# A change to a kernel

A Trainium2 kernel in Tile. Each change is traced through the code before it is run; then its result is given, and at the end why.

## The inputs

From the reference program:

~~~python
D_MODEL = 4096
BATCH = 1
SEQ = 256
DEPTH = 1
CHUNK = 64
LEFT_CHUNKS = 8
BAND = LEFT_CHUNKS + 1
ATT_WIDTH = D_MODEL // 2
CONV_WIDTH = D_MODEL - ATT_WIDTH
N_HEADS = 16
HEAD_DIM = ATT_WIDTH // N_HEADS
MAX_REL = 256
CONV_K = 31
PLE_DIM = 256
EPS = 1e-6
NEG_INF = -1e30
IN_COLS = 4 * ATT_WIDTH + 3 * CONV_WIDTH
kernel_name = "hymba_chunked_attn_conformer_conv_block"
_drawn_inputs = setup_inputs
def setup_inputs(seed: int = 0) -> dict:
    key = jax.random.key(seed)
    ks = jax.random.split(key, 20)
    n = jax.random.normal
    f = jnp.float32
    return {
        "x": n(ks[0], (BATCH, SEQ, D_MODEL), f),
        "p": n(ks[1], (DEPTH, BATCH, SEQ, PLE_DIM), f),
        "norm_in_g": 1.0 + 0.05 * n(ks[2], (DEPTH, D_MODEL), f),
        "w_in": n(ks[3], (DEPTH, D_MODEL, IN_COLS), f) * D_MODEL ** -0.5,
        "rel_table": 0.1 * n(ks[4], (DEPTH, N_HEADS, 2 * MAX_REL + 1), f),
        "w_dw": n(ks[5], (DEPTH, CONV_K, CONV_WIDTH), f) * CONV_K ** -0.5,
        "b_dw": 0.02 * n(ks[6], (DEPTH, CONV_WIDTH), f),
        "conv_ln_g": 1.0 + 0.05 * n(ks[7], (DEPTH, CONV_WIDTH), f),
        "conv_ln_b": 0.02 * n(ks[8], (DEPTH, CONV_WIDTH), f),
        "w_pw": n(ks[9], (DEPTH, CONV_WIDTH, CONV_WIDTH), f) * CONV_WIDTH ** -0.5,
        "b_pw": 0.02 * n(ks[10], (DEPTH, CONV_WIDTH), f),
        "attn_out_g": 1.0 + 0.05 * n(ks[11], (DEPTH, ATT_WIDTH), f),
        "conv_out_g": 1.0 + 0.05 * n(ks[12], (DEPTH, CONV_WIDTH), f),
        "w_out": n(ks[13], (DEPTH, D_MODEL, D_MODEL), f) * D_MODEL ** -0.5,
        "ple_norm_g": 1.0 + 0.05 * n(ks[14], (DEPTH, D_MODEL), f),
        "w_ple_gate": n(ks[15], (DEPTH, D_MODEL, D_MODEL), f) * D_MODEL ** -0.5,
        "b_ple_gate": 0.02 * n(ks[16], (DEPTH, D_MODEL), f),
        "w_ple": n(ks[17], (DEPTH, PLE_DIM, D_MODEL), f) * PLE_DIM ** -0.5,
        "final_g": 1.0 + 0.05 * n(ks[18], (D_MODEL,), f),
    }
def setup_inputs(seed=0):
    import zlib
    import numpy as np
    out = dict(_drawn_inputs(seed))
    spreads = {}
    factors = {'b_dw': 3.814,
     'conv_ln_g': 2.827,
     'conv_ln_b': 8.0,
     'b_pw': 5.087,
     'attn_out_g': 3.434,
     'conv_out_g': 3.451,
     'ple_norm_g': 27.21,
     'b_ple_gate': 64.0}
    for name, (base, spread) in spreads.items():
        noise = np.random.default_rng([zlib.crc32(name.encode()), seed]).standard_normal(out[name].shape)
        drawn = base * np.exp(spread * noise) if base else spread * noise
        out[name] = __import__('jax').numpy.asarray(drawn.astype(out[name].dtype))
    for name, factor in factors.items():
        out[name] = (out[name] * factor).astype(out[name].dtype)
    return out
~~~

## The kernel

This version passes the check below. Parts that the changes do not touch are left out, as marked.

~~~python
from collections import deque
from contextlib import ExitStack
from functools import partial
import concourse.bass as bass
import concourse.tile as tile
from concourse import mybir
from concourse.masks import make_identity
from concourse._compat import with_exitstack
F32 = mybir.dt.float32
F32R = mybir.dt.float32r
AF = mybir.ActivationFunctionType
ALU = mybir.AluOpType
AX = mybir.AxisListType
P = 128
NB = 512
KC = 2
FIRST = 2
WARM = 5
EPS = 1e-6
NEG = -1e30
@with_exitstack
def hybrid_block(
# ... lines 23 to 44 left out
):
    nc = tc.nc
    _, T, D = x.shape
    NH = T // P
    AW = attn_out_g.shape[1]
    CW = conv_out_g.shape[1]
    H = rel_table.shape[1]
    HD = AW // H
    TAPS = w_dw.shape[1]
    PAD = TAPS - 1
    PLE = p.shape[3]
    KD = D // P
    KCW = CW // P
    GH = NB // HD
    MAXR = (rel_table.shape[2] - 1) // 2
    assert HD == P and NH == 2
    cpool = ctx.enter_context(tc.tile_pool(name="cpool", bufs=1))
    big = ctx.enter_context(tc.tile_pool(name="big", bufs=12))
    act = ctx.enter_context(tc.tile_pool(name="act", bufs=8))
    wpool = ctx.enter_context(tc.tile_pool(name="wpool", bufs=5))
    ps_acc = ctx.enter_context(tc.tile_pool(name="ps_acc", bufs=4, space=bass.MemoryType.PSUM))
    ps_tmp = ctx.enter_context(tc.tile_pool(name="ps_tmp", bufs=4, space=bass.MemoryType.PSUM))
    first_scratch = ExitStack()
    spool = first_scratch.enter_context(tc.tile_pool(name="spool", bufs=2))
    def tmp_psum():
        return ps_tmp.tile([P, 512], F32, tag="tmp", name="tmp_ps")
    pin = tc.keep_in_program_order
    gin_rows = spool.tile([KD, P], F32, name="gin_rows", bufs=1)
    nc.sync.dma_start(gin_rows, norm_in_g[0].rearrange("(k q) -> k q", q=P))
    o_q, o_k, o_v, o_za = 0, AW, 2 * AW, 3 * AW
    o_a, o_g, o_zc = 4 * AW, 4 * AW + CW, 4 * AW + 2 * CW
    w_in0 = w_in[0]
    x_first = act.tile([P, NH, NB], F32, tag="act", name="xin")
    w_first = []
    for k in range(FIRST):
        t = wpool.tile([P, KC, NB], F32, tag="w", name="wt")
# ... lines 81 to 86 left out
    idle = spool.tile([P, NB], mybir.dt.bfloat16, name="idle", bufs=1)
    nc.vector.memset(idle, 0.0)
    idle_out = cpool.tile([P, 1], F32, name="idle_out")
    pin(nc.scalar.activation(idle_out, idle[:, :1], AF.Identity))
    idle_ps = tmp_psum()
    for _ in range(WARM):
        pin(nc.tensor.matmul(idle_ps, idle[:, :P], idle, start=True, stop=True))
    ident = cpool.tile([P, P], F32, name="ident")
    make_identity(nc, ident)
    mean_w = spool.tile([P, P], F32, name="mean_w", bufs=1)
    nc.gpsimd.memset(mean_w, 1.0 / CW)
    ones = spool.tile([P, P], F32, name="ones", bufs=1)
    nc.gpsimd.memset(ones, 1.0)
    mhalf = cpool.tile([P, NH], F32, name="mhalf")
    nc.gpsimd.memset(mhalf, -0.5)
    def rsqrt(dst, src, n):
        nc.vector.tensor_scalar(dst, src, 1.0 / n, EPS, ALU.mult, ALU.add)
        nc.gpsimd.tensor_tensor(dst, dst, mhalf[:, : dst.shape[1]], ALU.pow)
    gin_ps = tmp_psum()
    nc.tensor.transpose(gin_ps[:, :KD], gin_rows, ident[:KD, :KD])
    g_in = cpool.tile([P, KD], F32, name="g_in")
    pin(nc.vector.tensor_copy(g_in, gin_ps[:, :KD]))
    def big_tile():
        return big.tile([P, 4, 2, T], F32R, tag="big", name="big_t")
    def split_from_psum(dst, i, src, scale):
        hi, lo = dst[:, i, 0, :], dst[:, i, 1, :]
        return (
            nc.scalar.activation(hi, src, AF.Identity, scale=scale),
            nc.vector.scalar_tensor_tensor(
                lo, src, scale, hi.bitcast(F32), ALU.mult, ALU.subtract
            ),
        )
    def transposed(src, blocks, then=lambda ins: None):
        pt = tmp_psum()
        for i, b in enumerate(blocks):
            for h in range(NH):
                then(
                    nc.tensor.transpose(
                        pt[:, i * T + h * P : i * T + (h + 1) * P],
                        src[:, h, b * P : (b + 1) * P],
                        ident,
                    )
                )
        return [pt[:, i * T : (i + 1) * T] for i in range(len(blocks))]
    def transposed_split(src, dst, g, col0, **kw):
        for pair in range(2):
            blocks = (2 * pair, 2 * pair + 1)
            for b, pt in zip(blocks, transposed(src, blocks, **kw)):
                split_from_psum(dst, b, pt, g[:, col0 + b : col0 + b + 1])
    later = deque()
    def fill(n):
        for _ in range(min(n, len(later))):
            later.popleft()()
    def weight_parts(w, col, k0, kc, tiles=None):
        wt = wpool.tile([P, KC, NB], F32, tag="w", name="wt")
        nc.sync.dma_start(
            wt[:, :kc, :],
            w[k0 * P : (k0 + kc) * P, col : col + NB].rearrange("(k q) n -> q k n", q=P),
        )
        return parts_of(wt, kc, tiles)[0]
    def part_tiles():
        return [wpool.tile([P, KC, NB], F32R, tag=tag, name=tag, bufs=3) for tag in ("wh", "wl")]
    def parts_of(wt, kc, tiles=None):
        if tiles is None:
            tiles = part_tiles()
        wh, wl = tiles
        made = (
            nc.scalar.copy(wh[:, :kc, :], wt[:, :kc, :]),
            nc.vector.tensor_tensor(
                wl[:, :kc, :], wt[:, :kc, :], wh[:, :kc, :].bitcast(F32), ALU.subtract
            ),
        )
        return (wh, wl), made
    def accumulate(acc, h, lhs, kb, wh, wl, k, kblocks, kinds=range(3)):
        t, i = lhs[kb // 4], kb % 4
        xh = t[:, i, 0, h * P : (h + 1) * P]
        xl = t[:, i, 1, h * P : (h + 1) * P]
        for kind in kinds:
            a, b = ((xh, wh), (xl, wh), (xh, wl))[kind]
            nc.tensor.matmul(
                acc, a, b[:, k, :],
                start=kb == 0 and kind == 0, stop=kb == kblocks - 1 and kind == 2,
            )
    def product(w, col, lhs, kblocks, pool=None, tag="acc", ahead=None, lag=(), given=()):
        acc = [
            (pool or ps_acc).tile([P, NB], F32, tag=tag, name=f"acc{h}") for h in range(NH)
        ]
        starts = list(range(len(given))) + list(range(len(given), kblocks, KC))
        kept = starts[len(starts) - len(lag) :] if lag else []
        held = []
        for k0 in starts:
            kc = 1 if k0 < len(given) else min(KC, kblocks - k0)
            if k0 < len(given):
                wh, wl = given[k0]
                for kind in range(3):
                    for h in range(NH):
                        accumulate(acc[h], h, lhs, k0, wh, wl, 0, kblocks, (kind,))
                continue
            keep = k0 in kept
            wh, wl = weight_parts(w, col, k0, kc, lag[kept.index(k0)] if keep else None)
            if keep:
                held.append((k0, kc, wh, wl))
            for k in range(kc):
                for h in range(1 if keep else NH):
                    accumulate(acc[h], h, lhs, k0 + k, wh, wl, k, kblocks)
                if ahead and given and k0 + k == len(given):
                    ahead(k0)
            if ahead:
                ahead(k0 + kc)
            fill(2)
        def rest():
            for k0, kc, wh, wl in held:
                for k in range(kc):
                    accumulate(acc[1], 1, lhs, k0 + k, wh, wl, k, kblocks)
        return (acc, rest) if lag else acc
    def combine(dst, at, pts, g):
        s = spool.tile([P, NB], F32, tag="row", name="s_comb", bufs=3)
        a = spool.tile([P, NB], F32, tag="row", name="a_comb", bufs=3)
        nc.scalar.activation(a[:, :T], pts[0], AF.Identity, scale=g[:, :1])
        a00, a10 = a[:, :P], a[:, P:T]
        s3, s5, s2, s4 = (s[:, i * P : (i + 1) * P] for i in range(4))
        stt = nc.vector.scalar_tensor_tensor
        nc.vector.tensor_tensor(s3, a00, a10, ALU.subtract)
        stt(s5, pts[1][:, P:], g[:, 1:2], a10, ALU.mult, ALU.subtract)
        stt(s2, s5, -1.0, a00, ALU.mult, ALU.subtract)
        stt(s4, pts[1][:, :P], g[:, 1:2], s2, ALU.mult, ALU.add)
        hi, lo = dst[:, at : at + 2, 0, :], dst[:, at : at + 2, 1, :]
        src = s.rearrange("q (i t) -> q i t", t=T)
        nc.scalar.copy(hi, src)
        nc.vector.tensor_tensor(lo, src, hi.bitcast(F32), ALU.subtract)
    def pair_parts(src):
        tiles = [spool.tile([P, 2, NB], F32R, tag=tag, name=tag, bufs=2) for tag in ("uh", "ul")]
        return parts_of(src, 2, tiles)[0]
    def mixed_product(w, col, lhs, comb, order, after=None):
        c = [[ps_acc.tile([P, NB], F32, tag="acc", name=f"acc{h}{j}") for j in range(2)] for h in range(NH)]
        helper = {}
        begun, ends = set(), {}
        for n, (_, seven) in enumerate(order):
            for name in ("P1", "P5", "P6", "P7", "P2", "P3", "P4") if seven else ("P2", "P3", "P4", "X"):
                ends[name] = n
        banks = {"P2": c[0][0], "P3": c[0][1], "P4": c[1][0], "X": c[1][1]}
        made = []
        def add(name, x, w2, n, final):
            for kind, (a, b) in enumerate(((x[0], w2[0]), (x[1], w2[0]), (x[0], w2[1]))):
                made.append(
                    nc.tensor.matmul(
                        banks[name], a, b, start=name not in begun,
                        stop=final and ends[name] == n and kind == 2,
                    )
                )
                begun.add(name)
        def block(kb, h):
            t = lhs[kb // 4]
            return [t[:, kb % 4, q, h * P : (h + 1) * P] for q in range(2)]
        for n, (pair, seven) in enumerate(order):
            wts = []
            for k in range(2):
                wt = wpool.tile([P, 2, NB], F32, tag="w", name="wt")
                kb = 2 * pair + k
                nc.sync.dma_start(
                    wt,
                    w[kb * P : (kb + 1) * P, col : col + 2 * NB].rearrange("q (j n) -> q j n", n=NB),
                )
                wts.append(wt)
            if not seven:
                for k in range(2):
                    wh, wl = parts_of(wts[k], 2)[0]
                    for j in range(2):
                        for h in range(NH):
                            name = (("P2", "P3"), ("P4", "X"))[h][j]
                            add(name, block(2 * pair + k, h), (wh[:, j], wl[:, j]), n, k == 1)
                continue
            if not helper:
                for name in ("P1", "P5", "P7", "P6"):
                    helper[name] = ps_tmp.tile([P, NB], F32, tag="tmp", name=f"acc_{name}")
                banks.update(helper)
            w0, w1 = wts
            ua = spool.tile([P, 2, NB], F32, tag="u", name="ua")
            ub = spool.tile([P, 2, NB], F32, tag="u", name="ub")
            plus = partial(nc.vector.tensor_tensor, op=ALU.add)
            w0h, w0l = parts_of(w0, 1)[0]
            plus(ua[:, 0], w0[:, 0], w0[:, 1])
# ... lines 269 to 273 left out
            ubh, ubl = pair_parts(ub)
            first = len(made)
            def s_of(i):
                t, at = comb(pair)
                return [t[:, at + i // 2, q, (i % 2) * P : (i % 2 + 1) * P] for q in range(2)]
            k0, k1 = 2 * pair, 2 * pair + 1
            add("P1", block(k0, 0), (w0h[:, 0], w0l[:, 0]), n, True)
            add("P5", s_of(1), (uah[:, 0], ual[:, 0]), n, True)
            add("P7", s_of(0), (uah[:, 1], ual[:, 1]), n, True)
            add("P2", block(k1, 0), (w1h[:, 0], w1l[:, 0]), n, True)
            add("P3", s_of(3), (w1h[:, 1], w1l[:, 1]), n, True)
            add("P6", s_of(2), (ubh[:, 0], ubl[:, 0]), n, True)
            add("P4", block(k1, 1), (ubh[:, 1], ubl[:, 1]), n, True)
            if after is not None and len(begun) and first >= 0 and not getattr(add, "tied", False):
                tc.add_manual_dep(
                    made[first].ins, after.ins.name,
                    mybir.DependencyInfo(mybir.DependencyClass.NoSync, mybir.DependencyReason.DATA),
                    reason="transposes before helpers",
                )
                add.tied = True
        return c, helper
    def square_sum(dst, src):
        junk = spool.tile([P, NB], mybir.dt.bfloat16, tag="junk", name="junk")
        nc.scalar.activation(junk, src, AF.Square, accum_out=dst)
    def rstd_of(partial, n, name):
        r = cpool.tile([P, partial.shape[1]], F32, name=name)
        nc.vector.tensor_reduce(r, partial, AX.X, ALU.add)
        rsqrt(r, r, n)
        return r
    ssq_x = cpool.tile([P, NH, D // NB], F32, name="ssq_x")
    xT = []
    squares = [[partial(square_sum, ssq_x[:, h, :1], x_first[:, h, :]) for h in range(NH)]]
    def load_x(c):
        xin = act.tile([P, NH, NB], F32, tag="act", name="xin")
        loaded = nc.sync.dma_start(
            xin, x[0, :, c * NB : (c + 1) * NB].rearrange("(h q) n -> q h n", q=P)
        )
        xT.append(big_tile())
        if c == 1:
            pin(loaded)
            transposed_split(xin, xT[-1], g_in, 4 * c, then=pin)
        else:
            transposed_split(xin, xT[-1], g_in, 4 * c)
        squares.append(
            [partial(square_sum, ssq_x[:, h, c : c + 1], xin[:, h, :]) for h in range(NH)]
        )
        while len(squares) > (0 if c == D // NB - 1 else 2):
            later.extend(squares.pop(0))
    def first_operands():
        given = []
        xT.append(big_tile())
        for blocks in ((0,), (1,), (2, 3)):
# ... lines 326 to 335 left out
    rows = [(conv_ln_g, KCW), (conv_ln_b, KCW), (b_dw, KCW), (attn_out_g, AW // P),
            (conv_out_g, KCW), (ple_norm_g, KD)]
    n_rows = sum(n for _, n in rows)
    at = [sum(n for _, n in rows[:i]) for i in range(len(rows))]
    prm_rows = spool.tile([n_rows, P], F32, name="prm_rows", bufs=1)
    DWC = 4
    DWR = TAPS * KCW // DWC
    dw_rows = spool.tile([DWR, DWC, P], F32, tag="stage", name="dw_rows")
    def load_parameters():
        for (src, n), r0 in zip(rows, at):
            nc.sync.dma_start(prm_rows[r0 : r0 + n, :], src[0].rearrange("(k q) -> k q", q=P))
        taps = w_dw[0].rearrange("t (b j q) -> (t b) j q", j=DWC, q=P)
        for lo, hi in ((0, DWR // 32 * 32), (DWR // 32 * 32, DWR)):
            nc.sync.dma_start(dw_rows[lo:hi], taps[lo:hi])
    def load_ahead(kb):
        if kb == KD // 2:
            load_parameters()
        if kb % 4 == 2 and kb // 4 + 1 < D // NB:
            load_x(kb // 4 + 1)
    given, made = first_operands()
# ... lines 356 to 358 left out
    r_x = rstd_of(ssq_x, D, "r_x")
    prm_ps = tmp_psum()
    nc.tensor.transpose(prm_ps[:, :n_rows], prm_rows, ident[:n_rows, :n_rows])
    prm = cpool.tile([P, n_rows], F32, name="prm")
    nc.vector.tensor_copy(prm, prm_ps[:, :n_rows])
    ln_g, ln_b, bdw, ga, gc, gp = (prm[:, a : a + n] for a, (_, n) in zip(at, rows))
    dw = spool.tile([P, KCW, TAPS], F32, name="dw", bufs=1)
# ... lines 366 to 375 left out
    def conv_tap(cv, uT, i, b, k):
        if k == 0:
            nc.vector.tensor_scalar(
                cv[:, i, :], uT[:, i, :T], dw[:, b, 0:1], bdw[:, b : b + 1], ALU.mult, ALU.add
            )
        else:
            nc.vector.scalar_tensor_tensor(
                cv[:, i, :], uT[:, i, k : k + T], dw[:, b, k : k + 1], cv[:, i, :],
                ALU.mult, ALU.add,
            )
    def glu_conv(c):
        accg = product(w_in0, o_g + c * NB, xT, KD) if c else gate_0
        sg = spool.tile([P, NH, NB], F32, tag="stage", name="sg")
# ... lines 389 to 391 left out
        uT = spool.tile([P, 4, PAD + T], F32, tag="hd", name="uT", bufs=5)
# ... lines 393 to 397 left out
        for pair in range(2):
# ... lines 399 to 410 left out
        cv = act.tile([P, 4, T], F32, tag="act", name="cv")
# ... lines 412 to 416 left out
    def layer_norm_swish():
        add = nc.gpsimd.tensor_tensor
        st = {}
        def hd_tile(name):
            return spool.tile([P, 4, T], F32, tag="hd", name=name, bufs=5)
        def fold(s):
            add(s[:, :2, :], s[:, :2, :], s[:, 2:, :], ALU.add)
            add(s[:, 0, :], s[:, 0, :], s[:, 1, :], ALU.add)
            return s[:, 0, :]
        def stat(key, m):
            st[key] = cpool.tile([P, T], F32, tag="ln_stat", name=key)
            nc.scalar.copy(st[key], m)
        def mean(s):
            m = tmp_psum()
            nc.tensor.matmul(m[:, :T], mean_w, fold(s), start=True, stop=True)
            stat("mu", m[:, :T])
        def total(c):
            if c == 0:
                st["s"] = hd_tile("lnsum")
                add(st["s"], conv[0], conv[1], ALU.add)
            elif c > 1:
                add(st["s"], st["s"], conv[c], ALU.add)
        def center(c, i):
            cv = conv[c]
            nc.vector.tensor_tensor(cv[:, i, :], cv[:, i, :], st["mu"], ALU.subtract)
        def square(c):
            s = hd_tile("sq")
            nc.scalar.activation(s, conv[c], AF.Square)
            if c == 0:
                st["q"] = s
            else:
                add(st["q"], st["q"], s, ALU.add)
        def variance(s):
            s = fold(s)
            m = tmp_psum()
            for h in range(NH):
                nc.tensor.matmul(
                    m[:, h : h + 1], s[:, h * P : (h + 1) * P], mean_w[:, :1],
                    start=True, stop=True,
                )
            st["r"] = cpool.tile([P, NH], F32, name="r_ln")
            rsqrt(st["r"], m[:, :NH], 1)
        def spread(s):
            m = tmp_psum()
            for h in range(NH):
                d = s[:, 0, h * P : (h + 1) * P]
                nc.vector.tensor_scalar(d, ident, st["r"][:, h : h + 1], None, ALU.mult)
                nc.tensor.matmul(m[:, h * P : (h + 1) * P], ones, d, start=True, stop=True)
            stat("rs", m[:, :T])
        def swish(c, i):
            cv, b = conv[c], 4 * c + i
            nc.vector.tensor_tensor(cv[:, i, :], cv[:, i, :], st["rs"], ALU.mult)
            nc.scalar.activation(
                cv[:, i, :], cv[:, i, :], AF.Silu,
                scale=ln_g[:, b : b + 1], bias=ln_b[:, b : b + 1],
            )
        def split(c, i):
            if i == 0:
                uS.append(big_tile())
            hi, lo = uS[c][:, i, 0, :], uS[c][:, i, 1, :]
            nc.scalar.copy(hi, conv[c][:, i, :])
            nc.vector.tensor_tensor(lo, conv[c][:, i, :], hi.bitcast(F32), ALU.subtract)
        n = len(conv)
        rest = [lambda: None] * 4
        later.extend(partial(total, c) for c in range(n))
# ... lines 482 to 494 left out
    y_a = []
    ssq_a = cpool.tile([P, NH, AW // NB], F32, name="ssq_a")
    def to_heads(acc, name):
        st = spool.tile([P, NH, NB], F32, tag="stage", name="st")
        for h in range(NH):
            nc.scalar.activation(st[:, h, :], acc[h], AF.Identity, scale=r_x[:, h : h + 1])
        t = spool.tile([P, GH, T], F32, tag="hd", name=name, bufs=5)
        for pair in range(GH // 2):
# ... lines 503 to 515 left out
    def attention(g, qT, kT, v, bias):
        y = act.tile([P, NH, NB], F32, tag="act", name="y_a")
        for hd in range(GH):
# ... lines 519 to 521 left out
            s = spool.tile([P, P + T], F32, tag="s", name="s")
            nm = spool.tile([P, NH], F32, tag="nm", name="nm")
            den = spool.tile([P, NH], F32, tag="den", name="den")
# ... lines 525 to 539 left out
            pT = spool.tile([P, 3 * P], F32, tag="pT", name="pT")
# ... lines 541 to 553 left out
    def heads(g):
        bias = spool.tile([P, GH, T], F32, tag="hd", name="bias", bufs=5)
# ... lines 556 to 568 left out
        v = spool.tile([P, NH, NB], F32, tag="hd", name="v", bufs=5)
# ... lines 570 to 575 left out
    for g in range(n_g):
        if g + 1 < n_g:
            glu_conv(g + 1)
        else:
            layer_norm_swish()
        heads(g)
    r_a = rstd_of(ssq_a, AW, "r_a")
    def broadcast_row(src, n0, n):
        t = spool.tile([P, n], F32, tag="row", name="row", bufs=3)
        nc.sync.dma_start(
            t, bass.AP(tensor=src.tensor, offset=src.offset + n0, ap=[[0, P], [1, n]])
        )
        return t
    fill(len(later))
    first_scratch.close()
    spool = ctx.enter_context(tc.tile_pool(name="lpool", bufs=2))
    y_c = []
    ssq_c = cpool.tile([P, NH, CW // NB], F32, name="ssq_c")
    for c in range(CW // NB):
        row = broadcast_row(b_pw, c * NB, NB)
        acc = product(w_pw[0], c * NB, uS, KCW)
        y = act.tile([P, NH, NB], F32, tag="act", name="y_c")
        for h in range(NH):
            nc.vector.tensor_tensor(y[:, h, :], acc[h], row, ALU.add)
            square_sum(ssq_c[:, h, c : c + 1], y[:, h, :])
        y_c.append(y)
    r_c = rstd_of(ssq_c, CW, "r_c")
    def gated(y, col, r_y):
        acc = product(w_in0, col, xT, KD)
        sz = spool.tile([P, NH, NB], F32, tag="stage", name="sz")
        for h in range(NH):
            nc.scalar.activation(sz[:, h, :], acc[h], AF.Silu, scale=r_x[:, h : h + 1])
            nc.vector.scalar_tensor_tensor(
                y[:, h, :], y[:, h, :], r_y[:, h : h + 1], sz[:, h, :], ALU.mult, ALU.mult
            )
    def to_operand(y, g, c):
        yT.append(big_tile())
        transposed_split(y, yT[-1], g, 4 * c)
    yT = []
    for c, y in enumerate(y_a):
        gated(y, o_za + c * NB, r_a)
        to_operand(y, ga, c)
    for c, y in enumerate(y_c):
        gated(y, o_zc + c * NB, r_c)
    for c, y in enumerate(y_c):
        to_operand(y, gc, c)
    hs, hT, hS = [], [], []
    last_transpose = []
    def hT_last(ins):
        last_transpose[:] = [ins]
    ssq_h = cpool.tile([P, NH, D // NB], F32, name="ssq_h")
    for c in range(D // NB):
        hc = act.tile([P, NH, NB], F32, tag="act", name="hc")
        nc.sync.dma_start(
            hc, x[0, :, c * NB : (c + 1) * NB].rearrange("(h q) n -> q h n", q=P)
        )
        acc = product(w_out[0], c * NB, yT, KD)
        for h in range(NH):
            nc.vector.tensor_tensor(hc[:, h, :], acc[h], hc[:, h, :], ALU.add)
            square_sum(ssq_h[:, h, c : c + 1], hc[:, h, :])
        t = big_tile()
        if c % 2 == 0:
            hS.append(big_tile())
        for pair in range(2):
            blocks = (2 * pair, 2 * pair + 1)
            pts = transposed(hc, blocks, then=hT_last)
            for b, pt in zip(blocks, pts):
                split_from_psum(t, b, pt, gp[:, 4 * c + b : 4 * c + b + 1])
            if pair == 0 and c < D // NB - 1:
                combine(hS[c // 2], 2 * (c % 2), pts, gp[:, 4 * c : 4 * c + 2])
        hs.append(hc)
        hT.append(t)
    r_h = rstd_of(ssq_h, D, "r_h")
    pin = spool.tile([P, NH, PLE], F32, tag="stage", name="pin")
    nc.sync.dma_start(pin, p[0, 0].rearrange("(h q) n -> q h n", q=P))
    pT = spool.tile([P, PLE // P, 2, T], F32R, tag="pT_in", name="pT_in", bufs=1)
    ppt = tmp_psum()
    for b in range(PLE // P):
        for h in range(NH):
            nc.tensor.transpose(
                ppt[:, b * T + h * P : b * T + (h + 1) * P], pin[:, h, b * P : (b + 1) * P], ident
            )
        split_from_psum(pT, b, ppt[:, b * T : (b + 1) * T], 1.0)
    n_f = D // NB
    ssq_f = cpool.tile([P, NH, n_f], F32, name="ssq_f")
    def add_gated(c, h, acc, pacc, row, fg):
        hc, gt = hs[c][:, h, :], gts[h]
        nc.vector.scalar_tensor_tensor(gt, acc, r_h[:, h : h + 1], row, ALU.mult, ALU.add)
        nc.scalar.activation(gt, gt, AF.Sigmoid)
        nc.vector.tensor_tensor(gt, pacc, gt, ALU.mult)
        last = c == n_f - 1
        (nc.vector if last else nc.gpsimd).tensor_tensor(hc, hc, gt, ALU.add)
        square_sum(ssq_f[:, h, c : c + 1], hc)
        if not last:
            nc.gpsimd.tensor_tensor(hc, hc, fg, ALU.mult)
    def finish(h, fg):
        r = rstd_of(ssq_f[:, h : h + 1, :], D, f"r_f{h}")
        for c in range(n_f - 1, -1, -1):
            hc = hs[c][:, h, :]
            if c == n_f - 1:
                nc.vector.scalar_tensor_tensor(hc, hc, r, fg, ALU.mult, ALU.mult)
            elif c % 2:
                nc.vector.tensor_scalar(hc, hc, r, None, ALU.mult)
            else:
                nc.scalar.activation(hc, hc, AF.Identity, scale=r)
            nc.sync.dma_start(out[0, h * P : (h + 1) * P, c * NB : (c + 1) * NB], hc)
    def add_gated_pair(c0, c, helper):
        rows = [broadcast_row(b_ple_gate, (c0 + j) * NB, NB) for j in range(2)]
        z = [spool.tile([P, 2, NB], F32, tag="stage", name="z") for _ in range(2)]
        tt, stt = nc.vector.tensor_tensor, nc.vector.scalar_tensor_tensor
        r = [r_h[:, h : h + 1] for h in range(NH)]
        z00, z01, z10, z11 = z[0][:, 0], z[0][:, 1], z[1][:, 0], z[1][:, 1]
        nc.scalar.copy(z10, helper["P1"])
        stt(z00, helper["P1"], r[0], rows[0], ALU.mult, ALU.add)
        tt(z10, helper["P6"], z10, ALU.add)
        tt(z01, helper["P5"], z10, ALU.add)
        stt(z01, z01, r[0], rows[1], ALU.mult, ALU.subtract)
        tt(z10, helper["P7"], z10, ALU.add)
        tt(z11, helper["P5"], z10, ALU.add)
        stt(z10, z10, r[1], rows[0], ALU.mult, ALU.add)
        stt(z11, z11, r[1], rows[1], ALU.mult, ALU.subtract)
        pacc = [
            product(w_ple[0], (c0 + j) * NB, [pT], PLE // P, pool=ps_tmp, tag="tmp")
            for j in range(2)
        ]
        for j in range(2):
            fg = broadcast_row(final_g, (c0 + j) * NB, NB)
            for h in range(NH):
                gt, hc = z[h][:, j], hs[c0 + j][:, h, :]
                stt(gt, c[h][j], r[h], gt, ALU.mult, ALU.subtract if j else ALU.add)
                nc.scalar.activation(gt, gt, AF.Sigmoid)
                tt(gt, pacc[j][h], gt, ALU.mult)
                tt(hc, hc, gt, ALU.add)
                square_sum(ssq_f[:, h, c0 + j : c0 + j + 1], hc)
                tt(hc, hc, fg, ALU.mult)
    def units(text):
        return [(int(u.rstrip("*")), u.endswith("*")) for u in text.split()]
    first_order = units("1 3 5 7 0* 9 2* 4* 11 6* 13 8* 10* 15 12* 14")
    order = units("1 0* 3 2* 5 4* 7 6* 9 8* 11 10* 13 12* 15 14")
    for c0 in range(0, n_f - 2, 2):
        add_gated_pair(
            c0,
            *mixed_product(
                w_ple_gate[0], c0 * NB, hT, lambda pair: (hS[pair // 4], pair % 4),
                order if c0 else first_order, None if c0 else last_transpose[0],
            ),
        )
    for c in range(n_f - 2, n_f):
        row = broadcast_row(b_ple_gate, c * NB, NB)
        fg = broadcast_row(final_g, c * NB, NB)
        pacc = product(w_ple[0], c * NB, [pT], PLE // P, pool=ps_tmp, tag="tmp")
        gt = spool.tile([P, NH, NB], F32, tag="stage", name="gt")
        gts = [gt[:, h, :] for h in range(NH)]
        if c < n_f - 1:
            acc = product(w_ple_gate[0], c * NB, hT, KD)
            for h in range(NH):
                add_gated(c, h, acc[h], pacc[h], row, fg)
        else:
            keep = [big_tile().rearrange("q a b t -> q (a b t)") for _ in range(4)]
            lag = [
                [t[:, i * KC * NB : (i + 1) * KC * NB].rearrange("q (k n) -> q k n", n=NB) for i in range(2)]
                for t in keep
            ] + [None] * 3
            acc, rest = product(w_ple_gate[0], c * NB, hT, KD, lag=lag)
            add_gated(c, 0, acc[0], pacc[0], row, fg)
            rest()
            finish(0, fg)
            add_gated(c, 1, acc[1], pacc[1], row, fg)
            finish(1, fg)
_INS = ['x', 'p', 'norm_in_g', 'w_in', 'rel_table', 'w_dw', 'b_dw', 'conv_ln_g', 'conv_ln_b',
        'w_pw', 'b_pw', 'attn_out_g', 'conv_out_g', 'w_out', 'ple_norm_g', 'w_ple_gate',
        'b_ple_gate', 'w_ple', 'final_g']
_OUTS = [((1, 256, 4096), 'float32')]
def kernel(**inputs):
# ... lines 750 to 756 left out
    for name in _INS:
        a = _np.ascontiguousarray(inputs[name])
        arrays[f"in_{name}_dram"] = a
        args.append(nc.dram_tensor(f"in_{name}_dram", a.shape, _mybir.dt.from_np(a.dtype), kind="ExternalInput").ap())
    for i, (shape, dtype) in enumerate(_OUTS):
        dt = _mybir.dt.from_np(_np.dtype(dtype))
        args.append(nc.dram_tensor(f"out_{i}_dram", shape, dt, kind="ExternalOutput").ap())
# ... lines 764 to 769 left out
~~~

## The check

Each version is built for the chip and then run in the instruction-level simulator with its race detector on. The run must end, and the outputs must be finite and agree with the reference within bounds. A version can fail by a data race, a semaphore race, a deadlock, NaN or inf, wrong values, a read of memory that it has not written, or a refusal by the build. The simulator fills memory that was never written with NaN and refuses most reads of bytes that still belong to an earlier tile. Tile gives a tile its slot at its first write; tiles of one tag take their slots in the order in which the code first writes them, while other ready work may be reordered; a deadlock over slots is found when the kernel is built.

## Change 1, to the kernel above

~~~diff
--- before.py
+++ after.py
@@ -116,17 +116,19 @@
                 lo, src, scale, hi.bitcast(F32), ALU.mult, ALU.subtract
             ),
         )
+    last_transpose = []
     def transposed(src, blocks, then=lambda ins: None):
         pt = tmp_psum()
         for i, b in enumerate(blocks):
             for h in range(NH):
-                then(
+                last_transpose[:] = [
                     nc.tensor.transpose(
                         pt[:, i * T + h * P : i * T + (h + 1) * P],
                         src[:, h, b * P : (b + 1) * P],
                         ident,
                     )
-                )
+                ]
+                then(*last_transpose)
         return [pt[:, i * T : (i + 1) * T] for i in range(len(blocks))]
     def transposed_split(src, dst, g, col0, **kw):
         for pair in range(2):
@@ -167,7 +169,7 @@
                 acc, a, b[:, k, :],
                 start=kb == 0 and kind == 0, stop=kb == kblocks - 1 and kind == 2,
             )
-    def product(w, col, lhs, kblocks, pool=None, tag="acc", ahead=None, lag=(), given=()):
+    def product(w, col, lhs, kblocks, pool=None, tag="acc", ahead=None, lag=(), given=(), fills=2):
         acc = [
             (pool or ps_acc).tile([P, NB], F32, tag=tag, name=f"acc{h}") for h in range(NH)
         ]
@@ -193,31 +195,62 @@
                     ahead(k0)
             if ahead:
                 ahead(k0 + kc)
-            fill(2)
+            fill(fills)
         def rest():
             for k0, kc, wh, wl in held:
                 for k in range(kc):
                     accumulate(acc[1], 1, lhs, k0 + k, wh, wl, k, kblocks)
         return (acc, rest) if lag else acc
-    def combine(dst, at, pts, g):
+    def combined_parts(dst, at, a, a01, a11, g):
         s = spool.tile([P, NB], F32, tag="row", name="s_comb", bufs=3)
-        a = spool.tile([P, NB], F32, tag="row", name="a_comb", bufs=3)
-        nc.scalar.activation(a[:, :T], pts[0], AF.Identity, scale=g[:, :1])
-        a00, a10 = a[:, :P], a[:, P:T]
+        a00, a10 = a[:, :P], a[:, P:]
         s3, s5, s2, s4 = (s[:, i * P : (i + 1) * P] for i in range(4))
         stt = nc.vector.scalar_tensor_tensor
         nc.vector.tensor_tensor(s3, a00, a10, ALU.subtract)
-        stt(s5, pts[1][:, P:], g[:, 1:2], a10, ALU.mult, ALU.subtract)
+        stt(s5, a11, g, a10, ALU.mult, ALU.subtract)
         stt(s2, s5, -1.0, a00, ALU.mult, ALU.subtract)
-        stt(s4, pts[1][:, :P], g[:, 1:2], s2, ALU.mult, ALU.add)
+        stt(s4, a01, g, s2, ALU.mult, ALU.add)
         hi, lo = dst[:, at : at + 2, 0, :], dst[:, at : at + 2, 1, :]
         src = s.rearrange("q (i t) -> q i t", t=T)
         nc.scalar.copy(hi, src)
         nc.vector.tensor_tensor(lo, src, hi.bitcast(F32), ALU.subtract)
+    def combine(dst, at, pts, g):
+        a = spool.tile([P, NB], F32, tag="row", name="a_comb", bufs=3)
+        nc.scalar.activation(a[:, :T], pts[0], AF.Identity, scale=g[:, :1])
+        combined_parts(dst, at, a[:, :T], pts[1][:, :P], pts[1][:, P:], g[:, 1:2])
+    def combine_again(dst, at, t, i):
+        a = spool.tile([P, NB], F32, tag="row", name="a_comb", bufs=3)
+        nc.vector.tensor_tensor(
+            a.rearrange("q (i t) -> q i t", t=T), t[:, i : i + 2, 0, :].bitcast(F32),
+            t[:, i : i + 2, 1, :].bitcast(F32), ALU.add,
+        )
+        combined_parts(dst, at, a[:, :T], a[:, T : T + P], a[:, T + P :], 1.0)
+    def comb_tile(combs):
+        if len(combs) < D // NB // 2 - 1:
+            combs.append(big_tile())
+        else:
+            combs.append(spool.tile([P, 4, 2, T], F32R, tag="comb", name="comb_t", bufs=1))
+    def operand(src, g, c, tiles, combs):
+        t = big_tile()
+        if c % 2 == 0:
+            comb_tile(combs)
+        for pair in range(2):
+            blocks = (2 * pair, 2 * pair + 1)
+            pts = transposed(src, blocks)
+            for b, pt in zip(blocks, pts):
+                split_from_psum(t, b, pt, g[:, b : b + 1])
+            if pair == 0 and c < D // NB - 1:
+                combine(combs[c // 2], 2 * (c % 2), pts, g[:, :2])
+        tiles.append(t)
     def pair_parts(src):
         tiles = [spool.tile([P, 2, NB], F32R, tag=tag, name=tag, bufs=2) for tag in ("uh", "ul")]
         return parts_of(src, 2, tiles)[0]
-    def mixed_product(w, col, lhs, comb, order, after=None):
+    def units(text):
+        return [(int(u.rstrip("*")), u.endswith("*")) for u in text.split()]
+    steady = units("1 0* 3 2* 5 4* 7 6* 9 8* 11 10* 13 12* 15 14")
+    delayed = units("1 3 5 7 0* 9 2* 11 4* 13 6* 15 8* 10 12 14")
+    late = units("1 3 5 7 9 11 13 15 0* 2 4* 6 8* 10* 12 14")
+    def mixed_product(w, col, lhs, comb, order, on_helpers, ahead=None, fills=0, on_begin=None):
         c = [[ps_acc.tile([P, NB], F32, tag="acc", name=f"acc{h}{j}") for j in range(2)] for h in range(NH)]
         helper = {}
         begun, ends = set(), {}
@@ -238,7 +271,10 @@
         def block(kb, h):
             t = lhs[kb // 4]
             return [t[:, kb % 4, q, h * P : (h + 1) * P] for q in range(2)]
+        last_seven = max(n for n, (_, seven) in enumerate(order) if seven)
         for n, (pair, seven) in enumerate(order):
+            if ahead:
+                ahead(pair)
             wts = []
             for k in range(2):
                 wt = wpool.tile([P, 2, NB], F32, tag="w", name="wt")
@@ -255,8 +291,10 @@
                         for h in range(NH):
                             name = (("P2", "P3"), ("P4", "X"))[h][j]
                             add(name, block(2 * pair + k, h), (wh[:, j], wl[:, j]), n, k == 1)
+                fill(fills)
                 continue
-            if not helper:
+            begins = not helper
+            if begins:
                 for name in ("P1", "P5", "P7", "P6"):
                     helper[name] = ps_tmp.tile([P, NB], F32, tag="tmp", name=f"acc_{name}")
                 banks.update(helper)
@@ -274,7 +312,7 @@
             ubh, ubl = pair_parts(ub)
             first = len(made)
             def s_of(i):
-                t, at = comb(pair)
+                t, at = comb[pair // 4], pair % 4
                 return [t[:, at + i // 2, q, (i % 2) * P : (i % 2 + 1) * P] for q in range(2)]
             k0, k1 = 2 * pair, 2 * pair + 1
             add("P1", block(k0, 0), (w0h[:, 0], w0l[:, 0]), n, True)
@@ -284,14 +322,18 @@
             add("P3", s_of(3), (w1h[:, 1], w1l[:, 1]), n, True)
             add("P6", s_of(2), (ubh[:, 0], ubl[:, 0]), n, True)
             add("P4", block(k1, 1), (ubh[:, 1], ubl[:, 1]), n, True)
-            if after is not None and len(begun) and first >= 0 and not getattr(add, "tied", False):
+            if begins and on_begin:
+                on_begin()
+            if begins:
                 tc.add_manual_dep(
-                    made[first].ins, after.ins.name,
+                    made[first].ins, last_transpose[0].ins.name,
                     mybir.DependencyInfo(mybir.DependencyClass.NoSync, mybir.DependencyReason.DATA),
-                    reason="transposes before helpers",
+                    reason="transposes before the helpers take their banks",
                 )
-                add.tied = True
-        return c, helper
+            if n == last_seven:
+                on_helpers(helper)
+            fill(fills)
+        return c
     def square_sum(dst, src):
         junk = spool.tile([P, NB], mybir.dt.bfloat16, tag="junk", name="junk")
         nc.scalar.activation(junk, src, AF.Square, accum_out=dst)
@@ -600,62 +642,81 @@
             square_sum(ssq_c[:, h, c : c + 1], y[:, h, :])
         y_c.append(y)
     r_c = rstd_of(ssq_c, CW, "r_c")
-    def gated(y, col, r_y):
-        acc = product(w_in0, col, xT, KD)
-        sz = spool.tile([P, NH, NB], F32, tag="stage", name="sz")
-        for h in range(NH):
-            nc.scalar.activation(sz[:, h, :], acc[h], AF.Silu, scale=r_x[:, h : h + 1])
-            nc.vector.scalar_tensor_tensor(
-                y[:, h, :], y[:, h, :], r_y[:, h : h + 1], sz[:, h, :], ALU.mult, ALU.mult
+    tt, stt = nc.vector.tensor_tensor, nc.vector.scalar_tensor_tensor
+    def helper_sums(helper, z):
+        z01, z10, z11 = z[0][:, 1], z[1][:, 0], z[1][:, 1]
+        nc.scalar.copy(z10, helper["P1"])
+        tt(z10, helper["P6"], z10, ALU.add)
+        tt(z01, helper["P5"], z10, ALU.add)
+        tt(z10, helper["P7"], z10, ALU.add)
+        tt(z11, helper["P5"], z10, ALU.add)
+    def sum_tiles():
+        return [spool.tile([P, 2, NB], F32, tag="stage", name="z") for _ in range(NH)]
+    xS = []
+    for c in range(D // NB - 1):
+        if c % 2 == 0:
+            comb_tile(xS)
+        combine_again(xS[c // 2], 2 * (c % 2), xT[c], 0)
+    def gated(ys, c0, col, r_y, order):
+        z = sum_tiles()
+        def on_helpers(helper):
+            nc.scalar.copy(z[0][:, 0], helper["P1"])
+            helper_sums(helper, z)
+        acc = mixed_product(w_in0, col + c0 * NB, xT, xS, order, on_helpers, fills=2)
+        for h, j in ((0, 0), (1, 0), (0, 1), (1, 1)):
+            zz, y = z[h][:, j], ys[c0 + j][:, h, :]
+            tt(zz, acc[h][j], zz, ALU.subtract if j else ALU.add)
+            nc.scalar.activation(zz, zz, AF.Silu, scale=r_x[:, h : h + 1])
+            later.append(partial(stt, y, y, r_y[:, h : h + 1], zz, ALU.mult, ALU.mult))
+    for ys, o_z, r_y in ((y_a, o_za, r_a), (y_c, o_zc, r_c)):
+        for c0 in range(0, len(ys), 2):
+            gated(ys, c0, o_z, r_y, delayed if ys is y_a and c0 == 0 else steady)
+    fill(len(later))
+    yT, yS = [], []
+    def y_ahead(pair):
+        while len(yT) < min(pair // 2 + 2, D // NB):
+            c = len(yT)
+            y, g, at = (y_a[c], ga, 4 * c) if c < len(y_a) else (y_c[c - len(y_a)], gc, 4 * (c - len(y_a)))
+            operand(y, g[:, at : at + 4], c, yT, yS)
+    hs, hT, hS = [], [], []
+    ssq_h = cpool.tile([P, NH, D // NB], F32, name="ssq_h")
+    for c0 in range(0, D // NB, 2):
+        for j in range(2):
+            hc = act.tile([P, NH, NB], F32, tag="act", name="hc")
+            c = c0 + j
+            nc.sync.dma_start(
+                hc, x[0, :, c * NB : (c + 1) * NB].rearrange("(h q) n -> q h n", q=P)
             )
-    def to_operand(y, g, c):
-        yT.append(big_tile())
-        transposed_split(y, yT[-1], g, 4 * c)
-    yT = []
-    for c, y in enumerate(y_a):
-        gated(y, o_za + c * NB, r_a)
-        to_operand(y, ga, c)
-    for c, y in enumerate(y_c):
-        gated(y, o_zc + c * NB, r_c)
-    for c, y in enumerate(y_c):
-        to_operand(y, gc, c)
-    hs, hT, hS = [], [], []
-    last_transpose = []
-    def hT_last(ins):
-        last_transpose[:] = [ins]
-    ssq_h = cpool.tile([P, NH, D // NB], F32, name="ssq_h")
-    for c in range(D // NB):
-        hc = act.tile([P, NH, NB], F32, tag="act", name="hc")
-        nc.sync.dma_start(
-            hc, x[0, :, c * NB : (c + 1) * NB].rearrange("(h q) n -> q h n", q=P)
-        )
-        acc = product(w_out[0], c * NB, yT, KD)
-        for h in range(NH):
-            nc.vector.tensor_tensor(hc[:, h, :], acc[h], hc[:, h, :], ALU.add)
-            square_sum(ssq_h[:, h, c : c + 1], hc[:, h, :])
-        t = big_tile()
-        if c % 2 == 0:
-            hS.append(big_tile())
-        for pair in range(2):
-            blocks = (2 * pair, 2 * pair + 1)
-            pts = transposed(hc, blocks, then=hT_last)
-            for b, pt in zip(blocks, pts):
-                split_from_psum(t, b, pt, gp[:, 4 * c + b : 4 * c + b + 1])
-            if pair == 0 and c < D // NB - 1:
-                combine(hS[c // 2], 2 * (c % 2), pts, gp[:, 4 * c : 4 * c + 2])
-        hs.append(hc)
-        hT.append(t)
+            hs.append(hc)
+        def on_helpers(helper):
+            z = sum_tiles()
+            h00, h01, h10, h11 = (hs[c0 + j][:, h, :] for h in range(NH) for j in range(2))
+            tt(h00, helper["P1"], h00, ALU.add)
+            helper_sums(helper, z)
+            tt(h01, h01, z[0][:, 1], ALU.subtract)
+            tt(h10, h10, z[1][:, 0], ALU.add)
+            tt(h11, h11, z[1][:, 1], ALU.subtract)
+        acc = mixed_product(
+            w_out[0], c0 * NB, yT, yS, steady if c0 else late, on_helpers,
+            ahead=None if c0 else y_ahead, fills=2,
+        )
+        for h, j in ((0, 0), (1, 0), (0, 1), (1, 1)):
+            hc = hs[c0 + j][:, h, :]
+            tt(hc, acc[h][j], hc, ALU.add)
+            later.append(partial(square_sum, ssq_h[:, h, c0 + j : c0 + j + 1], hc))
+    fill(len(later))
     r_h = rstd_of(ssq_h, D, "r_h")
-    pin = spool.tile([P, NH, PLE], F32, tag="stage", name="pin")
-    nc.sync.dma_start(pin, p[0, 0].rearrange("(h q) n -> q h n", q=P))
-    pT = spool.tile([P, PLE // P, 2, T], F32R, tag="pT_in", name="pT_in", bufs=1)
-    ppt = tmp_psum()
-    for b in range(PLE // P):
-        for h in range(NH):
-            nc.tensor.transpose(
-                ppt[:, b * T + h * P : b * T + (h + 1) * P], pin[:, h, b * P : (b + 1) * P], ident
-            )
-        split_from_psum(pT, b, ppt[:, b * T : (b + 1) * T], 1.0)
+    def h_ahead(pair):
+        while len(hT) < min(pair // 2 + 2, D // NB):
+            c = len(hT)
+            operand(hs[c], gp[:, 4 * c : 4 * c + 4], c, hT, hS)
+    pT = []
+    def embedding():
+        pin = spool.tile([P, NH, PLE], F32, tag="stage", name="pin")
+        nc.sync.dma_start(pin, p[0, 0].rearrange("(h q) n -> q h n", q=P))
+        pT.append(hS[-1][:, 2:, :, :])
+        for b, pt in enumerate(transposed(pin, range(PLE // P))):
+            split_from_psum(pT[0], b, pt, 1.0)
     n_f = D // NB
     ssq_f = cpool.tile([P, NH, n_f], F32, name="ssq_f")
     def add_gated(c, h, acc, pacc, row, fg):
@@ -679,51 +740,47 @@
             else:
                 nc.scalar.activation(hc, hc, AF.Identity, scale=r)
             nc.sync.dma_start(out[0, h * P : (h + 1) * P, c * NB : (c + 1) * NB], hc)
-    def add_gated_pair(c0, c, helper):
-        rows = [broadcast_row(b_ple_gate, (c0 + j) * NB, NB) for j in range(2)]
-        z = [spool.tile([P, 2, NB], F32, tag="stage", name="z") for _ in range(2)]
-        tt, stt = nc.vector.tensor_tensor, nc.vector.scalar_tensor_tensor
-        r = [r_h[:, h : h + 1] for h in range(NH)]
-        z00, z01, z10, z11 = z[0][:, 0], z[0][:, 1], z[1][:, 0], z[1][:, 1]
-        nc.scalar.copy(z10, helper["P1"])
-        stt(z00, helper["P1"], r[0], rows[0], ALU.mult, ALU.add)
-        tt(z10, helper["P6"], z10, ALU.add)
-        tt(z01, helper["P5"], z10, ALU.add)
-        stt(z01, z01, r[0], rows[1], ALU.mult, ALU.subtract)
-        tt(z10, helper["P7"], z10, ALU.add)
-        tt(z11, helper["P5"], z10, ALU.add)
-        stt(z10, z10, r[1], rows[0], ALU.mult, ALU.add)
-        stt(z11, z11, r[1], rows[1], ALU.mult, ALU.subtract)
+    def gated_pair(c0, order, ahead):
+        z = sum_tiles()
+        rows, fgs = [], []
+        def on_begin():
+            rows.extend(broadcast_row(b_ple_gate, (c0 + j) * NB, NB) for j in range(2))
+        def on_helpers(helper):
+            stt(z[0][:, 0], helper["P1"], r_h[:, :1], rows[0], ALU.mult, ALU.add)
+            helper_sums(helper, z)
+            for h, j in ((1, 0), (0, 1), (1, 1)):
+                zz = z[h][:, j]
+                stt(
+                    zz, zz, r_h[:, h : h + 1], rows[j],
+                    ALU.mult, ALU.subtract if j else ALU.add,
+                )
+            fgs.extend(broadcast_row(final_g, (c0 + j) * NB, NB) for j in range(2))
+        acc = mixed_product(
+            w_ple_gate[0], c0 * NB, hT, hS, order, on_helpers, ahead=ahead, fills=4,
+            on_begin=on_begin,
+        )
+        if not pT:
+            embedding()
         pacc = [
-            product(w_ple[0], (c0 + j) * NB, [pT], PLE // P, pool=ps_tmp, tag="tmp")
+            product(w_ple[0], (c0 + j) * NB, pT, PLE // P, pool=ps_tmp, tag="tmp", fills=0)
             for j in range(2)
         ]
-        for j in range(2):
-            fg = broadcast_row(final_g, (c0 + j) * NB, NB)
-            for h in range(NH):
-                gt, hc = z[h][:, j], hs[c0 + j][:, h, :]
-                stt(gt, c[h][j], r[h], gt, ALU.mult, ALU.subtract if j else ALU.add)
-                nc.scalar.activation(gt, gt, AF.Sigmoid)
-                tt(gt, pacc[j][h], gt, ALU.mult)
-                tt(hc, hc, gt, ALU.add)
-                square_sum(ssq_f[:, h, c0 + j : c0 + j + 1], hc)
-                tt(hc, hc, fg, ALU.mult)
-    def units(text):
-        return [(int(u.rstrip("*")), u.endswith("*")) for u in text.split()]
-    first_order = units("1 3 5 7 0* 9 2* 4* 11 6* 13 8* 10* 15 12* 14")
-    order = units("1 0* 3 2* 5 4* 7 6* 9 8* 11 10* 13 12* 15 14")
+        todo = []
+        for h, j in ((0, 0), (1, 0), (0, 1), (1, 1)):
+            gt, hc = z[h][:, j], hs[c0 + j][:, h, :]
+            stt(gt, acc[h][j], r_h[:, h : h + 1], gt, ALU.mult, ALU.subtract if j else ALU.add)
+            nc.scalar.activation(gt, gt, AF.Sigmoid)
+            later.append(partial(tt, gt, pacc[j][h], gt, ALU.mult))
+            todo.append(partial(tt, hc, hc, gt, ALU.add))
+            todo.append(partial(square_sum, ssq_f[:, h, c0 + j : c0 + j + 1], hc))
+            todo.append(partial(tt, hc, hc, fgs[j], ALU.mult))
+        later.extend(todo)
     for c0 in range(0, n_f - 2, 2):
-        add_gated_pair(
-            c0,
-            *mixed_product(
-                w_ple_gate[0], c0 * NB, hT, lambda pair: (hS[pair // 4], pair % 4),
-                order if c0 else first_order, None if c0 else last_transpose[0],
-            ),
-        )
+        gated_pair(c0, steady if c0 else late, None if c0 else h_ahead)
     for c in range(n_f - 2, n_f):
         row = broadcast_row(b_ple_gate, c * NB, NB)
         fg = broadcast_row(final_g, c * NB, NB)
-        pacc = product(w_ple[0], c * NB, [pT], PLE // P, pool=ps_tmp, tag="tmp")
+        pacc = product(w_ple[0], c * NB, pT, PLE // P, pool=ps_tmp, tag="tmp")
         gt = spool.tile([P, NH, NB], F32, tag="stage", name="gt")
         gts = [gt[:, h, :] for h in range(NH)]
         if c < n_f - 1:
~~~

### Trace

1. The diff, in order.
 - `transposed`: records every transpose in an outer `last_transpose`.
 - `product`: gains `fills`.
 - `combine`: its common part moves to `combined_parts`, and `combine_again` is new, on tag `row` (3 slots).
 - `comb_tile`, `operand`: three combination tiles on `big` (12 slots), the fourth on tag `comb` (1 slot).
 - `units` and the orders `steady`, `delayed`, `late`.
 - `mixed_product`: `ahead`, `on_begin`, `on_helpers` callbacks, a manual dependency, fills; returns only `c`.
 - `gated` and the `w_out` loop now go through `mixed_product`, with sum tiles on `stage`, deferred work in `later`, and `hc` on `act` (8 slots).
 - `embedding` now makes `pT` after the first gate product: `pin` on `stage`, `pT` inside `hS[-1]`.
 - `gated_pair`: `z` on `stage`, `rows` and `fgs` on `row`, `pacc` on `tmp`.

2. Orders. `late` is 1 3 5 7 9 11 13 15 0* 2 4* 6 8* 10* 12 14: sixteen distinct pairs. `delayed` and `steady` also cover 0 to 15. Starred pairs are even and at most 12. `operand` combines blocks 0 and 1 of chunk c, which is pair 2c, into `combs[c // 2]` at `2 * (c % 2)`. `s_of` reads `comb[pair // 4], pair % 4`. For pair 12, c = 6: both give tile 3, position 0. For pair 2, c = 1: both give tile 0, position 2. Indices agree, and chunk 7 is never needed.

3. Algebra. `helper_sums` gives z10 = P1+P6, z01 = P5+P1+P6, then z10 += P7, z11 = P5+z10. The replaced `add_gated_pair` formed the same sums. In `gated`, column j = 1 takes `acc - zz`, column 0 adds, with z00 = P1. In `w_out`, h01 and h11 have the sums subtracted before `acc` is added. The signs match. `combine_again` rebuilds blocks 0 and 1 as hi plus lo: `a[:, :T]` is block 0 (a00, a10), `a[:, T:]` is block 1 (a01, a11), with factor 1.0 because g is already inside. That agrees with `combine`.

4. Does `big` overflow? 8 `xT` plus 3 `xS` make 11, after the four `uS` tiles are last read by the `w_pw` products. The first `yT` tile can take the twelfth slot; later ones take slots of `xT` and `xS`, whose last readers are the `gated` products, which need no `yT`. The `hT` generation follows the same way. `keep` needs four: one spare and three from `hS`, last read at c0 = 4. The single `comb` slot passes xS[3], yS[3], hS[3] in turn. No cycle here.

5. Does `hc` on `act` block? `y_a` and `y_c` fill all 8 slots, and `hc` for chunks 0 and 1 is coded before `operand` transposes y. The `hc` DMA must wait until y_a[0] is released; those transposes need only `tmp` banks, `ident` and y, never `hc`. The weight DMAs use another tag and may go ahead. `hc` is first read in `on_helpers` at n = 13, and `y_ahead` has made all eight `yT` by pair 15 (n = 7). The wait has an exit.

6. PSUM. `ps_tmp` has four banks, and the helpers take all four from n = 8 in `late`. All transposes of the ahead calls are coded before that, and the manual dependency ties the first helper matmul behind the last one. `on_helpers` at the last seven (n = 13) reads the helpers, after which the banks free for the transposes in `embedding` and for `pacc`. `ps_acc` holds the four `c` banks. This much is consistent.

7. Space. In KiB per partition: `big` 96, `act` 32, `wpool` 20 + 24; `lpool`: row 6, stage 8, junk 2, uh/ul 16, u 8, comb 8 = 48. Sum 220 KiB = 225280 bytes. Printed `cpool` tiles: ident 512, prm 448, ln_stat 1024, g_in 128, three ssq tiles of 64, and eleven small ones at 32 each (352): 2656 bytes. Total 227936. The passing version, with `pT_in` at 4 KiB instead of `comb`, already comes to about 223840, so the ceiling applied must exceed 208 KiB; against 224 KiB (229376) 1440 bytes remain. Left-out lines could add `cpool` tiles, so this is a possible refusal, not a shown one.

8. `stage` across the generations. Tag `stage` in `lpool` has no own `bufs`, so 2 slots. In `gated`, two z tiles fill both; the next call writes its z at its last seven (n = 13 or 12), by which time `fill(2)` has issued the four deferred `stt` readers. `fill(len(later))` clears the last ones. In `w_out`, z is read wholly inside `on_helpers`. Each of these closes by its readers not needing the next `stage` tile.

9. `stage` in the first `gated_pair` (c0 = 0). Who holds the two slots when `pin` is written? Inside `mixed_product`, at n = 13, `on_helpers` executes
 `stt(z[0][:, 0], helper["P1"], ...)` and `nc.scalar.copy(z10, helper["P1"])`.
 So z[0] and z[1] are both first written there and take both slots. After the return: `if not pT: embedding()`, with
 `pin = spool.tile([P, NH, PLE], F32, tag="stage", name="pin")` and the DMA into it. `spool` is by then the `lpool` pool. `pin` is the third `stage` tile after these two in write order, so its DMA needs z[0] or z[1] released.

10. Can a z tile be released without `pin`? Its later readers: `stt(gt, acc...)`, the Sigmoid, then `later.append(partial(tt, gt, pacc[j][h], gt, ALU.mult))`, then `tt(hc, hc, gt, ALU.add)`. For both tiles the multiply reads `pacc`. `pacc` comes from `product(w_ple[0], ..., pT, ...)`, whose matmuls read `pT[0]`. `pT[0]` is written by `split_from_psum` from `transposed(pin, ...)`, which reads `pin`. So: pin's DMA waits on release of z; release of z waits on the multiply; multiply on `pacc`; `pacc` on `pT`; `pT` on `pin`. This is a closed ring.

11. Might reordering break the ring? First writes within one tag follow code order, so `pin` cannot pass z[0] and z[1]. Every other link is a data dependency. The earlier `stage` tiles are released, and with 2 slots, both held by z[0] and z[1], no third slot exists. The replaced code loaded `pin` before any pair began; that ordering is what went away.

12. Remaining places. `pT[0]` is `hS[-1][:, 2:, :, :]`, positions 2 and 3 of the `comb` tile, never written by `combine` since chunk 7 is skipped; shape [P,2,2,T] suits `accumulate` with i = 0, 1. `row` in `gated_pair`: two `rows` plus `fgs` on three slots; fgs[1] waits for a row whose readers are already coded and free of `fgs`. The next pair's rows wait on deferred `fgs` readers, drained by `fill(4)`, with no ring.

13. Weighing. The arithmetic, indices, `big`, `act` and PSUM paths hold on the printed lines. The space margin is thin but positive. The `stage` ring of steps 9 and 10 is certain on every schedule, and a slot deadlock shows when the kernel is built, before values exist. The forecast is a deadlock over the `stage` slots at `pin`.

Verdict before the run: it deadlocks (chance of passing: 3 in 100).

### Result

The version deadlocked.

~~~text
DeadlockException: Deadlock detected!
Tile pin_14619 (needed by I-14620, InstDMACopy from kernel.py::716) is waiting for a slot of tag 'stage' of pool 'lpool' (bufs=2); all of that tag's slots are held by z_13753, z_13754.
Tile row_14777 (needed by I-14778, InstDMACopy from kernel.py::627) is waiting for a slot of tag 'row' (without tag= or offset=, a tile's tag is its name) of pool 'lpool' (bufs=3); all of that tag's slots are held by row_14543, row_14545, row_14775.
Tile wh_14744 (needed by I-14746, InstTensorCopy from kernel.py::156) is waiting for a slot of tag 'wh' (without tag= or offset=, a tile's tag is its name) of pool 'wpool' (bufs=3); all of that tag's slots are held by wh_14634, wh_14654, wh_14734.
Tile wt_14878 (needed by I-14879, InstDMACopy from kernel.py::282) is waiting for a slot of tag 'w' of pool 'wpool' (bufs=5); all of that tag's slots are held by wt_14726, wt_14784, wt_14786, wt_14826, wt_14828.
Tile uh_14838 (needed by I-14840, InstTensorCopy from kernel.py::156) is waiting for a slot of tag 'uh' (without tag= or offset=, a tile's tag is its name) of pool 'lpool' (bufs=2); all of that tag's slots are held by uh_14740, uh_14750.
If the tiles on a line above must be live at the same time, raise bufs= for their tag or give some of them another tag.
  line 821, in kernel: with _tile.TileContext(nc) as tc:
~~~

## Trying a fix

Steps 9 and 10 found it: pin_14619 waits for tag 'stage' of 'lpool' (bufs=2), held by z_13753 and z_13754, which need `pacc`, hence `pin`. This repair takes `pin` off 'stage'; a `row` slot has its size, 2 KiB, and no holder that waits for `pin`.

~~~diff
--- before.py
+++ after.py
@@ -713,5 +713,5 @@
     pT = []
     def embedding():
-        pin = spool.tile([P, NH, PLE], F32, tag="stage", name="pin")
+        pin = spool.tile([P, NH, PLE], F32, tag="row", name="pin", bufs=3)
         nc.sync.dma_start(pin, p[0, 0].rearrange("(h q) n -> q h n", q=P))
         pT.append(hS[-1][:, 2:, :, :])
~~~

`pin` follows two `rows` and two `fgs` on three slots. The `rows` are last read in `on_helpers`, so both `fgs` and `pin` get slots without `pacc`. The transposes free `pin`; then `pacc` frees the z tiles and `fgs`, which lets the next pair's rows in. Space is unchanged, though its thin margin is unproved. A value error from the rewritten products could still show, but the printed algebra agrees. Chance of passing: 82 in 100.

The patched version passed the check.

The run confirms that moving `pin` off `stage` is enough. The patch cures the deadlock and keeps the whole change. One clause of the paragraph before the patch is false: "no holder that waits for `pin`". Both `fgs` tiles hold `row` slots until `pacc` exists; the third slot opens because the two `rows` end in `on_helpers`. The next pair's rows can now wait on `pin` directly, as well as through `fgs`. The patched version was not run on a chip.

## Why change 1 failed

The deciding rule is the one the trace uses: a tile written after its tag's slots are full needs a holder none of whose uses depends on it. It comes from the order of first writes within a tag and from `bufs`.

Before the change, `pin` was loaded, transposed and split, in code order, before any gate product wrote its z tiles, so its slot and its readers needed no z tile.

On a chip. The build stops while the instructions are being ordered, so no program exists and nothing reaches a chip.

The trace in hindsight. Steps 9 and 10 decided it, and step 11 rightly closed the way out by reordering. In step 8 the n = 12 belongs only to the first `gated` call, which runs `delayed`; every call after it runs `steady`, whose last seven is at n = 13, and the conclusion there stands.

Step 7 left a refusal for space open because of left-out lines. The patched version keeps the `comb` tile and the same `row` slot size, so its pass settles that doubt. The pass also bears out the index, sign and PSUM steps for the lines it shares. The `row` wait in the message does not contradict step 12: it lies downstream of the ring.

To carry over. When a tile is first written after others of its tag, list what the uses of each holder need; if that chain leads back to the new tile and such holders fill `bufs`, the build deadlocks.
